# A change to a kernel

A Trainium2 kernel in Tile for eight cores. Each change is traced through the code before it is run; then its result is given, and at the end why.

## The inputs

From the reference program:

~~~python
D_MODEL = 1024
BATCH = 1
SEQ = 512
DEPTH = 2
GRID_W = 64
CTX_LEN = 256
HEAD_DIM = 64
ATTN_DIM = D_MODEL // 2
N_Q_HEADS = ATTN_DIM // HEAD_DIM
N_KV_HEADS = N_Q_HEADS // 4
Q_PER_KV = N_Q_HEADS // N_KV_HEADS
KV_DIM = N_KV_HEADS * HEAD_DIM
GMLP_DIM = D_MODEL - ATTN_DIM
GMLP_GROUP_DIM = 128
N_GMLP_GROUPS = GMLP_DIM // GMLP_GROUP_DIM
CHUNK = 128
MIX_DIM = ATTN_DIM + GMLP_DIM
IN_DIM = ATTN_DIM + 2 * KV_DIM + 2 * GMLP_DIM
FF_DIM = 4 * D_MODEL
Q_BLOCK = 128
ROPE_THETA = 10000.0
EPS = 1e-6
N_MOD = 6
kernel_name = "hybrid_gmlp_gqa_prefix_dit"
_drawn_inputs = setup_float32
def setup_float32(seed: int = 0) -> dict:
    key = jax.random.key(0)
    ks = jax.random.split(key, 17)
    f32 = jnp.float32
    nrm = lambda k, shape, s: (jax.random.normal(k, shape, f32) * s)
    gain = lambda k, shape: 1.0 + 0.02 * jax.random.normal(k, shape, f32)
    return {
        "x": nrm(ks[0], (BATCH, SEQ, D_MODEL), 1.0),
        "c": nrm(ks[1], (BATCH, D_MODEL), 1.0),
        "ctx": nrm(ks[2], (BATCH, CTX_LEN, D_MODEL), 1.0),
        "c_ctx": nrm(ks[3], (D_MODEL,), 1.0),
        "w_mod": nrm(ks[4], (DEPTH, D_MODEL, N_MOD * D_MODEL), D_MODEL ** -0.5),
        "b_mod": nrm(ks[5], (DEPTH, N_MOD * D_MODEL), 0.02),
        "norm1_g": gain(ks[6], (DEPTH, D_MODEL)),
        "w_in": nrm(ks[7], (DEPTH, D_MODEL, IN_DIM), D_MODEL ** -0.5),
        "q_norm_g": gain(ks[8], (DEPTH, HEAD_DIM)),
        "k_norm_g": gain(ks[9], (DEPTH, HEAD_DIM)),
        "gmlp_norm_g": gain(ks[10], (DEPTH, GMLP_DIM)),
        "w_spatial": nrm(ks[11], (DEPTH, N_GMLP_GROUPS, CHUNK, CHUNK), CHUNK ** -0.5),
        "b_spatial": gain(ks[12], (DEPTH, N_GMLP_GROUPS, CHUNK)),
        "w_out": nrm(ks[13], (DEPTH, MIX_DIM, D_MODEL), MIX_DIM ** -0.5),
        "norm2_g": gain(ks[14], (DEPTH, D_MODEL)),
        "w_ff1": nrm(ks[15], (DEPTH, D_MODEL, FF_DIM), D_MODEL ** -0.5),
        "w_ff2": nrm(ks[16], (DEPTH, FF_DIM, D_MODEL), FF_DIM ** -0.5),
    }
def setup_float32(seed=0):
    import zlib
    import numpy as np
    out = dict(_drawn_inputs(seed))
    spreads = {}
    factors = {'ctx': 3.367,
     'norm1_g': 4.145,
     'q_norm_g': 8.0,
     'k_norm_g': 8.0,
     'gmlp_norm_g': 7.095,
     'b_spatial': 7.271,
     'norm2_g': 2.863}
    for name, (base, spread) in spreads.items():
        noise = np.random.default_rng([zlib.crc32(name.encode()), seed]).standard_normal(out[name].shape)
        drawn = base * np.exp(spread * noise) if base else spread * noise
        out[name] = __import__('jax').numpy.asarray(drawn.astype(out[name].dtype))
    for name, factor in factors.items():
        out[name] = (out[name] * factor).astype(out[name].dtype)
    return out
def setup_inputs():
    return {k: jnp.asarray(v).astype(jnp.bfloat16) for k, v in setup_float32(0).items()}
~~~

## The kernel

This version passes the check below.

~~~python
import einops
import numpy as np
import concourse.bass as bass
from concourse import mybir
BF = mybir.dt.bfloat16
F32 = mybir.dt.float32
ACTF = mybir.ActivationFunctionType
ALU = mybir.AluOpType
AX = mybir.AxisListType
ALL = ("core_a", "core_b", "hbm")
GROUPS = [list(range(8))]
EPS = 1e-6
def input_shard_spec():
    return {
        "w_ff1": (None, None, ALL),
        "w_ff2": (None, ALL, None),
        "w_spatial": (None, ("core_a", "core_b"), None, None),
        "b_spatial": (None, ("core_a", "core_b"), None),
        "gmlp_norm_g": (None, ("core_a", "core_b")),
    }
class Dyn:
    def __init__(self, size, **start):
        self.size, self.start = size, start
class Ref:
    def __init__(self, tile, chain, ids, whole=False):
        self.tile, self.chain, self.ids, self.whole = tile, chain, ids, whole
    def _next(self, step, ids, whole=False):
        return Ref(self.tile, self.chain + [step], ids, self.whole or whole)
    def __getitem__(self, key):
        keys = key if isinstance(key, tuple) else (key,)
        whole = False
        plain = []
        for k in keys:
            if isinstance(k, (slice, int)):
                plain.append(k)
            else:
                whole = True
                plain.append(slice(0, k.size))
        dyn = any(isinstance(k, Dyn) for k in keys)
        def step(a, eng):
            if not dyn:
                return a[key]
            return a[tuple(bass.ds(k.start[eng], k.size) if isinstance(k, Dyn) else k for k in keys)]
        return self._next(step, self.ids[tuple(plain)], whole)
    def rearrange(self, pattern, **kw):
        return self._next(lambda a, eng: a.rearrange(pattern, **kw), einops.rearrange(self.ids, pattern, **kw))
    def unsqueeze(self, d):
        return self._next(lambda a, eng: a.unsqueeze(d), np.expand_dims(self.ids, d))
    def broadcast_to(self, shape):
        return self._next(lambda a, eng: a.broadcast_to(shape), np.broadcast_to(self.ids, shape))
    def real(self, eng=None):
        a = self.tile.real()
        for step in self.chain:
            a = step(a, eng)
        return a
    def mask(self):
        t = self.tile
        m = np.zeros(t.free, bool)
        if self.whole:
            m[:] = True
        else:
            m[np.unique(self.ids[0]) % t.free] = True
        first, last = self.ids.reshape(self.ids.shape[0], -1)[[0, -1], 0] // t.free
        return int(first), int(last), m
    @property
    def n(self):
        return int(np.prod(self.ids.shape[1:]))
class Tile:
    def __init__(self, prog, pool, shape, dt, name, tag, bufs):
        self.pool, self.shape, self.dt, self.name, self.tag, self.bufs = pool, shape, dt, name, tag, bufs
        self.psum = pool is prog.psum
        self.free = int(np.prod(shape[1:]))
        self.ap = None
        self.writes, self.reads, self.users = [], [], 0
        self.ids = np.arange(shape[0] * self.free, dtype=np.int32).reshape(shape)
    def __getitem__(self, key):
        return Ref(self, [], self.ids)[key] if key != slice(None) else Ref(self, [lambda a, eng: a[:]], self.ids)
    def real(self):
        if self.ap is None:
            kw = dict(name=self.name)
            if self.tag:
                kw.update(tag=self.tag, bufs=self.bufs)
            self.ap = self.pool.tile(self.shape, self.dt, **kw)
        return self.ap
class Op:
    def __init__(self, eng, emit, dur, lat):
        self.eng, self.emit, self.dur, self.lat = eng, emit, dur, lat
        self.deps, self.outs, self.tiles, self.banks = {}, [], set(), ()
        self.start = self.end = None
        self.xfer = 0.0
        self.load = False
        self.release = 0.0
        self.bias = 0.0
        self.ins = None
class Engine:
    def __init__(self, prog, name, nc_engine):
        self.prog, self.name, self.e = prog, name, nc_engine
    def __getattr__(self, method):
        def call(*args, **kw):
            return self.prog.record({self.name: getattr(self.e, method)}, method, args, kw)
        return call
class Choice:
    def __init__(self, *engines):
        self.engines = engines
    def tensor_copy(self, *args):
        return self.engines[0].prog.record(
            {e.name: e.e.copy if e.name == "ACT" else e.e.tensor_copy for e in self.engines}, "tensor_copy", args, {})
    def tensor_tensor(self, *args):
        return self.engines[0].prog.record({e.name: e.e.tensor_tensor for e in self.engines}, "tensor_tensor", args, {})
class Program:
    def __init__(self, tc, psum):
        self.tc, self.psum, self.ops = tc, psum, []
        self.bias, self.window, self.filler, self.look = 0.0, 5, None, 0.02
    def tile(self, pool, shape, dt, name, tag="", bufs=1):
        return Tile(self, pool, list(shape), dt, name, tag, bufs)
    def touch(self, op, ref, write):
        t = ref.tile
        lo, hi, m = ref.mask()
        op.tiles.add(t)
        for o, l, h, mm in t.writes + (t.reads if write else []):
            if o is not op and l <= hi and lo <= h and (mm & m).any():
                op.deps[o] = True
        (t.writes if write else t.reads).append((op, lo, hi, m))
    def cost(self, eng, method, refs, outs, kw):
        n = max([r.n for r in refs] or [1])
        if method == "dma_start":
            return 0.6
        if eng == "PE":
            return max(0.027, outs[0].n / 1900)
        if eng == "DVE":
            mode = 1.0
            if not any(r.tile.psum for r in refs):
                small = all(r.tile.dt == BF for r in refs)
                if method == "tensor_tensor" and small:
                    mode = 2.0
                if method in ("tensor_copy", "tensor_scalar", "memset"):
                    mode = 4.0 if small else 2.0
            elif method == "tensor_copy" and all(r.tile.dt == BF for r in refs):
                mode = 2.0
            if method == "reciprocal":
                mode = 0.15
            columns = sum(r.n == 1 for r in refs) if method in ("tensor_scalar", "scalar_tensor_tensor") else 0
            return 0.07 + n / 960 / mode + 0.058 * columns
        if eng == "ACT":
            slow = 0.0 if any(r.tile.psum for r in refs if r not in outs) else 0.038
            return 0.055 + n / 1200 + slow + (0.09 if "accum_out" in kw or isinstance(kw.get("scale"), Ref) else 0)
        return 0.03 + n / (1150 if method in ("tensor_copy", "memset") else 390)
    def record(self, engines, method, args, kw):
        refs = [a for a in list(args) + list(kw.values()) if isinstance(a, Ref)]
        outs = [kw["out"]] if "out" in kw else [args[0]]
        outs = [o for o in outs if isinstance(o, Ref)]
        if "accum_out" in kw:
            outs.append(kw["accum_out"])
        reads = [r for r in refs if not any(r is o for o in outs)]
        alts = {e: self.cost(e, method, refs, outs, kw) for e in engines}
        eng = min(alts, key=alts.get)
        def emit():
            real = [a.real(op.eng) if isinstance(a, Ref) else a for a in args]
            rkw = {k: (a.real(op.eng) if isinstance(a, Ref) else a) for k, a in kw.items()}
            return engines[op.eng](*real, **rkw)
        op = Op(eng, emit, alts[eng], 0.2 if eng == "PE" else 0.14)
        op.alts = alts
        if eng == "PE":
            op.cols, op.rows = outs[0].n, args[1].ids.shape[0]
            op.head = outs[0].tile.last_pe.head if kw.get("start") is False else op
        for r in reads:
            self.touch(op, r, False)
        op.banks = tuple({r.tile for r in reads if r.tile.psum})
        for o in outs:
            self.touch(op, o, True)
            if eng == "PE":
                last = getattr(o.tile, "last_pe", None)
                if last is not None:
                    op.deps[last] = True
                o.tile.last_pe = op
        op.bias = self.bias
        self.ops.append(op)
        return op
    def load(self, engine, out, in_, nbytes, after=None, paced=False, release=0.0):
        op = self.record({engine.name: engine.e.dma_start}, "dma_start", (), dict(out=out, in_=in_))
        op.xfer, op.lat, op.release = nbytes / 360e3, 1.5, release
        if after is not None:
            op.deps[after] = True
            op.after = after
        op.load = paced
        return op
    def exchange(self, emit, dst, src, nbytes):
        op = Op("Pool", emit, 0.1, 1.6)
        op.alts = {"Pool": 0.1}
        op.xfer = nbytes / 360e3
        self.touch(op, src, False)
        self.touch(op, dst, True)
        op.bias = self.bias
        self.ops.append(op)
        return op
    def order(self):
        ops = self.ops
        users = {op: [] for op in ops}
        for op in ops:
            for d in op.deps:
                users[d].append(op)
            for t in op.tiles:
                t.users += 1
        tail = {}
        for op in reversed(ops):
            tail[op] = min(op.alts.values()) + op.xfer + max([op.lat + tail[u] for u in users[op]] or [0])
        for op in ops:
            if op.eng == "PE" and op.head is not op:
                tail[op] = max(tail[op], tail[op.head] + 0.01)
        left = {op: len(op.deps) for op in ops}
        slots = {}
        free_at = {}
        dma_free = 0.0
        flight = []
        ready = {e: [] for e in ("PE", "DVE", "ACT", "Pool", "SP")}
        avail = {op: op.release for op in ops}
        for op in ops:
            if not left[op]:
                for e in op.alts:
                    ready[e].append(op)
        clock = {e: 0.0 for e in ready}
        done = []
        for op in ops:
            op.tagged = [t for t in op.tiles if t.tag]
        held = {}
        turns = {}
        columns = {}
        def pe_time(start, op):
            tick = int((start * 1.012 + 9.6) / 3.4133)
            rate = 1200.0
            if columns.get(tick - 1, 0) >= 3060:
                rate = 1950.0 if columns.get(tick - 2, 0) >= 3060 else 2400.0
            columns[tick] = columns.get(tick, 0) + op.cols * op.rows / 128
            return max(0.027, op.cols / rate)
        while any(ready.values()):
            best = None
            for e, lst in ready.items():
                cand = []
                now, s0 = clock[e], 1e9
                for op in lst:
                    s = avail[op]
                    if s < now:
                        s = now
                    if s > s0:
                        continue
                    for t in op.banks:
                        if t in turns:
                            for x, end in turns[t].items():
                                if x != e and end + 0.16 > s:
                                    s = end + 0.16
                    if len(op.alts) > 1 and not all(
                            s + op.alts[e] <= max(avail[op], clock[x]) + d for x, d in op.alts.items()):
                        continue
                    for t in op.tagged:
                        if t not in slots:
                            f = free_at.setdefault(t.tag, [0.0] * t.bufs)
                            s = max(s, min(f)) if f else 1e9
                    if op.load and len(flight) >= self.window:
                        s = max(s, flight[-self.window])
                    if s <= s0:
                        cand.append((s, op))
                        s0 = min(s0, s + self.look)
                if not cand or s0 >= 1e9:
                    continue
                s, op = max((c for c in cand if c[0] <= s0), key=lambda c: tail[c[1]] + c[1].bias)
                if best is None or s < best[0]:
                    best = (s, op, e)
            assert best is not None, "no instruction can start"
            s, op, op.eng = best
            op.dur = pe_time(s, op) if op.eng == "PE" else op.alts[op.eng]
            for e in op.alts:
                ready[e].remove(op)
            for t in op.tiles:
                if t.tag and t not in slots:
                    f = free_at[t.tag]
                    f.remove(min(f))
                    slots[t] = True
            if op.eng == "PE" and self.filler and clock["PE"] > 2.0:
                while s - clock["PE"] > 0.3:
                    f = Op("PE", self.filler, 0.0, 0.0)
                    f.cols, f.rows, f.start = 512, 128, clock["PE"]
                    f.dur = pe_time(f.start, f)
                    clock["PE"] = f.end = f.start + f.dur
                    done.append(f)
            op.start = s
            clock[op.eng] = s + op.dur
            for t in op.banks:
                turns.setdefault(t, {})[op.eng] = s + op.dur
            end = s + op.dur
            if op.xfer:
                begin = max(dma_free, end + (0.7 if op.eng != "Pool" else 0.1))
                dma_free = begin + op.xfer
                end = dma_free
            fin = end + (op.lat if op.xfer else 0)
            if op.load:
                flight.append(fin)
            op.end = fin
            done.append(op)
            for t in op.tiles:
                t.users -= 1
                t_end = held[t] = max(held.get(t, 0), fin)
                if t.tag and t.users == 0:
                    free_at[t.tag].append(t_end + 0.1)
            for u in users[op]:
                lat = 0.0 if op.xfer else op.lat
                if op.eng == "PE" and "PE" in u.alts:
                    lat = 0.0
                avail[u] = max(avail[u], fin + lat)
                left[u] -= 1
                if not left[u]:
                    for e in u.alts:
                        ready[e].append(u)
        self.done = sorted(done, key=lambda o: o.start)
        return self.done
    def emit(self):
        flight = []
        for op in self.order():
            op.ins = op.emit()
            if getattr(op, "after", None) is not None:
                self.sync(op.ins, op.after.ins)
            if op.load:
                if len(flight) >= self.window:
                    self.sync(op.ins, flight[-self.window])
                flight.append(op.ins)
    def sync(self, later, earlier):
        self.tc.add_manual_dep(
            later.ins, earlier.ins.name,
            mybir.DependencyInfo(mybir.DependencyClass.Sync, mybir.DependencyReason.DATA),
            reason="load window")
def rope_table():
    t = np.arange(512)
    inv = 10000.0 ** (-np.arange(16, dtype=np.float32) / 16)
    pos = np.stack([t // 64, t % 64], axis=1).astype(np.float32)
    ang = pos[:, :, None] * inv[None, None, :]
    cos, sin = np.cos(ang), np.sin(ang)
    c = np.stack([cos, cos], axis=2).reshape(512, 64)
    s = np.stack([-sin, sin], axis=2).reshape(512, 64)
    tab = np.stack([c, s], axis=1).reshape(2, 2, 128, 2, 64)
    both = np.stack([tab, tab[:, ::-1]])
    return np.ascontiguousarray(both.transpose(0, 3, 1, 2, 4, 5)).astype(np.float32)
def kernel(tc, ins, outs):
    nc = tc.nc
    with tc.sbuf_pool(name="const", bufs=1) as cp, tc.sbuf_pool(name="work", bufs=2) as wp, \
            tc.psum_pool(name="psB", bufs=1) as pb:
        body(tc, nc, ins, outs, cp, wp, pb)
def body(tc, nc, ins, outs, cp, wp, pb):
    prog = Program(tc, pb)
    V, S, G, T, SY = (Engine(prog, n, e) for n, e in (
        ("DVE", nc.vector), ("ACT", nc.scalar), ("Pool", nc.gpsimd), ("PE", nc.tensor), ("SP", nc.sync)))
    def ct(name, shape, dt=F32):
        return prog.tile(cp, shape, dt, name)
    def wt(tag, shape, dt=F32, bufs=2):
        return prog.tile(wp, shape, dt, tag, tag, bufs)
    VS, VG = Choice(V, S), Choice(V, G)
    def nbytes(ref):
        return ref.ids.size * (2 if ref.tile.dt == BF else 4)
    def p1(shape, dt=F32):
        return prog.tile(pb, shape, dt, "p1", "p1", 7)
    BIAS = dict(s00=-101.0, x00=-14.0, c00=-48.0, h00=10.0, h01=78.0, h02=164.0, u00=-43.0, q00=124.0, t00=38.0, g00=7.0, o00=93.0, f00=-43.0, n00=-203.0, q01=155.0, t01=195.0, g01=47.0, o01=150.0, f01=274.0, n01=135.0, q02=166.0, t02=7.0, g02=8.0, o02=-29.0, f02=-157.0, n02=-40.0, q10=12.0, t10=58.0, g10=-79.0, o10=-69.0, f10=76.0, n10=-47.0, q11=-198.0, t11=-129.0, g11=-250.0, o11=-193.0, f11=-53.0, n11=-287.0, q12=109.0, p00=-59.0, a00=-31.0, p01=127.0, a01=45.0, p02=-49.0, a02=-143.0, p10=-62.0, a10=-116.0, p11=-345.0, a11=-150.0, m00=-11.0, m10=35.0)
    def rank(stage, l, g):
        prog.bias = BIAS.get(f"{stage}{l}{g}", 0.0)
    nc.scalar.preload_act_table_set("natural_log_exp_and_others")
    ctab = nc.inline_tensor(rope_table(), name="rope_tab")
    cc_r = ct("cc_r", [16, 128], BF)
    prog.load(SY, cc_r[0:8], ins["c"][:, :].rearrange("o (k p) -> (o k) p", p=128), 4096)
    prog.load(S, cc_r[8:16], ins["c_ctx"][:].rearrange("(k p) -> k p", p=128), 4096)
    wmod = [prog.tile(cp, [128, 8, 768], BF, "wmod0", "wmod", 1)]
    pid_s = nc.sync.partition_id()
    wm = ins["w_mod"]
    def mod_src(l, col, n):
        return wm[l].rearrange("(k p) n -> p k n", p=128)[:, :, bass.ds(col + pid_s * n, n)]
    prog.load(SY, wmod[0][:, :, 0:256], mod_src(0, 0, 256), nbytes(wmod[0][:, :, 0:256]))
    x_buf = prog.tile(cp, [128, 8, 1024], BF, "x_tok", "wout", 1)
    x_tok = x_buf[0:16, 0:6, :]
    xv = ins["x"][:, :, :].rearrange("o (c s i) d -> (o s) i c d", c=4, s=8, i=16)
    cv = ins["ctx"][:, :, :].rearrange("o (c s i) d -> (o s) i c d", c=2, s=8, i=16)
    prog.load(SY, x_tok[:, 4:6, :], cv[bass.ds(pid_s, 1)].rearrange("o i c d -> (o i) c d"), nbytes(x_tok[:, 4:6, :]))
    prog.load(SY, x_tok[:, 0:4, :], xv[bass.ds(pid_s, 1)].rearrange("o i c d -> (o i) c d"), nbytes(x_tok[:, 0:4, :]))
    jg = pid_s // 2
    jk = pid_s // 4
    pid_v = nc.vector.partition_id()
    hv = (pid_v % 2) * 16
    hw = 16 - hv
    vec = ct("vec", [128, 128], BF)
    prog.load(S, vec[0:96, :], ins["b_mod"][:, :].rearrange("l (a p) -> (l a) p", p=128), nbytes(vec[0:96, :]), release=2.0)
    prog.load(S, vec[96:112, :], ins["norm1_g"][:, :].rearrange("l (a p) -> (l a) p", p=128), nbytes(vec[96:112, :]), release=2.0)
    ident = ct("ident", [128, 128], BF)
    G.memset(ident[:], 1.0)
    G.affine_select(out=ident[:], in_=ident[:], compare_op=ALU.is_equal, fill=0.0, base=0,
                    pattern=[[-1, 128]], channel_multiplier=1)
    ones = ct("ones", [128, 128], BF)
    V.memset(ones[:], 1.0 / 1024)
    zeros = ct("zeros", [128, 512], BF)
    G.memset(zeros[:], 0.0)
    idle = prog.tile(pb, [128, 512], F32, "idle")
    prog.filler = lambda: nc.tensor.matmul(idle[:].real(), ones[:].real(), zeros[:].real(), start=True, stop=True)
    rank("s", 0, 0)
    th = ct("th", [128, 16])
    pc = p1([128, 16], BF)
    T.transpose(pc[:], cc_r[:], ident[0:16, 0:16])
    cf = ct("cf", [128, 16])
    V.tensor_copy(cf[:], pc[:])
    V.tensor_scalar(th[:], cf[:], -40.0, None, ALU.max)
    S.activation(th[:], th[:], ACTF.Exp, scale=-1.0)
    S.activation(th[:], th[:], ACTF.Ln, bias=1.0)
    S.activation(th[:], th[:], ACTF.Exp, scale=-1.0)
    sc = ct("sc", [128, 2, 8], BF)
    V.tensor_tensor(sc[:].rearrange("p y k -> p (y k)"), th[:], cf[:], ALU.mult)
    prog.bias = 0.0
    win, win_u, wout = [], [], []
    wi = ins["w_in"]
    def load(dst, src, ev=None):
        prog.load(SY, dst, src, nbytes(dst), ev, paced=True)
    def load_in(l, ev=None):
        w = ct(f"win{l}", [128, 8, 384], BF)
        u = ct(f"wu{l}", [128, 8, 128], BF)
        src = wi[l].rearrange("(k p) n -> p k n", p=128)
        for i, (dst, col, n) in enumerate((
                (w[:, :, 320:384], 512 + jk * 64, 64), (w[:, :, 128:192], 640 + jk * 64, 64),
                (w[:, :, 192:320], jg * 128, 128), (w[:, :, 0:128], 1280 + jg * 128, 128),
                (u[:], 768 + jg * 128, 128))):
            prog.load(SY, dst, src[:, :, bass.ds(col, n)], 2 * nbytes(dst),
                      ev if l or i >= 3 else None, paced=l > 0)
        win.append(w); win_u.append(u)
    def load_out(l, ev=None):
        w = prog.tile(cp, [128, 8, 1024], BF, f"wout{l}", "wout", 1)
        src = ins["w_out"][l].rearrange("(k p) n -> p k n", p=128)
        for h in range(8):
            load(w[:, h:h + 1], src[:, h:h + 1], ev)
        wout.append(w)
    wf1 = [ct(f"wf1_{l}", [128, 8, 512], BF) for l in range(2)]
    wf2 = [ct(f"wf2_{l}", [128, 4, 1024], BF) for l in range(2)]
    def load_f1(l, ev=None):
        a = wf1[l]
        src = ins["w_ff1"][l].rearrange("(k p) n -> p k n", p=128)
        for h in range(4):
            load(a[:, 2 * h:2 * h + 2], src[:, 2 * h:2 * h + 2], ev)
    def load_f2(l, ev=None):
        c = wf2[l]
        src = ins["w_ff2"][l].rearrange("(k p) n -> p k n", p=128)
        for h in range(4):
            load(c[:, h:h + 1], src[:, h:h + 1], ev)
    def load_mod0(ev):
        for h in range(4):
            load(wmod[0][:, 2 * h:2 * h + 2, 256:768], mod_src(0, 2048, 512)[:, 2 * h:2 * h + 2], ev)
    def load_mod1(ev):
        w = prog.tile(cp, [128, 8, 768], BF, "wmod1", "wmod", 1)
        for h in range(4):
            load(w[:, 2 * h:2 * h + 2], mod_src(1, 0, 768)[:, 2 * h:2 * h + 2], ev)
        wmod.append(w)
    pid_a = nc.scalar.partition_id()
    hs = pid_a % 2
    own_other = (Dyn(16, DVE=hv, ACT=hs * 16), Dyn(16, DVE=hw, ACT=16 - hs * 16))
    def small(dst, src, release):
        prog.load(SY, dst, src, nbytes(dst), release=release)
    tab = ct("tab", [128, 2, 2, 2, 64])
    gq = ct("gq", [128, 2, 64], BF)
    gk = ct("gk", [128, 2, 64], BF)
    small(gq[:], ins["q_norm_g"][:, :].unsqueeze(0).broadcast_to([128, 2, 64]), 4.0)
    small(gk[:], ins["k_norm_g"][:, :].unsqueeze(0).broadcast_to([128, 2, 64]), 4.0)
    small(tab[:], ctab[bass.ds(pid_s % 2, 1)].rearrange("o p g s t d -> (o p) g s t d"), 4.0)
    wsp = ct("wsp", [128, 2, 128], BF)
    small(wsp[:], ins["w_spatial"][:, :, :, :].rearrange("l o p q -> p (l o) q"), 10.0)
    bsp = ct("bsp", [128, 2, 128], BF)
    small(bsp[:], ins["b_spatial"][:, :, :].rearrange("l o p -> o l p").broadcast_to([128, 2, 128]), 10.0)
    gng_r = ct("gng_r", [2, 128], BF)
    small(gng_r[:], ins["gmlp_norm_g"][:, :], 10.0)
    vec2 = ct("vec2", [16, 128], BF)
    small(vec2[:], ins["norm2_g"][:, :].rearrange("l (a p) -> (l a) p", p=128), 10.0)
    RM = [ct("RM0a", [128, 8, 4]), ct("RM0b", [128, 8, 8]), ct("RM1", [128, 8, 12])]
    H = [[[ct(f"H{b}_{g}_{q}", [128, 8, 128], BF) for q in range(2)] for g in range(3)] for b in range(2)]
    RX = [[ct(f"RX{l}_{g}", [128, 16, 16], BF) for g in range(3 if l == 0 else 2)] for l in range(2)]
    RF = [[ct(f"RF_{g}_{q}", [128, 8, 128], BF) for q in range(2)] for g in range(3)]
    shared = [t[:].real() for t in RM + sum(H[0] + H[1] + RF, []) + RX[0] + RX[1] + [wf1[0], wf2[0]]]
    with tc.collective(replica_groups=GROUPS, shared_outs=shared, sems=54) as cc:
        sems = iter(cc.sems)
        def send(dst, src, **kw):
            s = next(sems)
            def emit():
                d = dst.real()
                ins = cc.remote_dma_broadcast_einops(d, src.real(), remote_sem=s, **kw)
                cc.wait_inc(s, ins, acquire=[d])
            prog.exchange(emit, dst, src, nbytes(dst))
        def ag(dst, src):
            send(dst, src, repeat="R p f -> S p R f")
        def a2a(dst, src):
            send(dst, src, rearrange="R p S f -> S p R f")
        vecT = ct("vecT", [128, 128])
        gng = ct("gng", [128, 2])
        M = [ct(f"M{l}", [128, 6, 8, 2]) for l in range(2)]
        A = [ct(f"A{l}", [128, 2, 8, 2]) for l in range(2)]
        def mod_send(l, b0, b1, rm):
            n = b1 - b0
            ps = p1([128, n, 2])
            for b in range(n):
                for k in range(8):
                    T.matmul(ps[:, b, :], wmod[l][:, k, (b0 + b) * 128:(b0 + b + 1) * 128], sc[:, :, k], start=(k == 0), stop=(k == 7))
            mp = ct(f"mp{l}_{b0}", [128, 2 * n])
            ev = VS.tensor_copy(mp[:], ps[:].rearrange("p b y -> p (b y)"))
            ag(rm[:], mp[:])
            return ev
        def mod_recv(l, f0, f1, rm, norms):
            m = M[l]
            m2 = m[:].rearrange("p a k y -> p (a k) y")[:, f0:f1]
            V.tensor_tensor(m2, rm[:].rearrange("p r (b y) -> p (r b) y", y=2), vecT[:, l * 48 + f0:l * 48 + f1].unsqueeze(2).broadcast_to([128, f1 - f0, 2]), ALU.add)
            for n in norms:
                gcol = vecT[:, 96 + n * 16 + l * 8:96 + n * 16 + l * 8 + 8]
                V.scalar_tensor_tensor(A[l][:, n], m[:, 1 + 3 * n], 1.0, gcol.unsqueeze(2).broadcast_to([128, 8, 2]), ALU.add, ALU.mult)
        rank("s", 0, 0)
        load_in(0, mod_send(0, 0, 2, RM[0]))
        rank("x", 0, 0)
        X = [ct(f"X{g}", [128, 8, 32]) for g in range(3)]
        for g in (2, 0, 1):
            px = p1([128, 8, 32], BF)
            for k in range(8):
                for e in range(2):
                    T.transpose(px[:, k, e * 16:e * 16 + 16], x_tok[:, 2 * g + e, k * 128:(k + 1) * 128], ident[0:16, 0:16])
            VS.tensor_copy(X[g][:], px[:])
        pv = p1([128, 112], BF)
        T.transpose(pv[:], vec[0:112, :], ident[0:112, 0:112])
        VS.tensor_copy(vecT[:, 0:112], pv[:])
        def bk(a):
            return a.unsqueeze(2).broadcast_to(list(a.ids.shape) + [32])
        def ln_exp(dst, src, scale):
            S.activation(dst, src, ACTF.Ln, bias=EPS, scale=scale)
            S.activation(dst, dst, ACTF.Exp, scale=-0.5)
        def rstd_of(g):
            sq = wt("sq", [128, 8, 32], BF)
            S.activation(sq[:], X[g][:], ACTF.Square)
            ss = p1([128, 32])
            for k in range(8):
                T.matmul(ss[:], ones[:], sq[:, k, :], start=(k == 0), stop=(k == 7))
            rs = wt("rs", [128, 32], bufs=3)
            ln_exp(rs[:], ss[:], 1.0)
            return rs
        def norm_send(l, n, g, hb, scaled=None):
            y = 1 if g == 2 else 0
            rs = None if scaled else rstd_of(g)
            t = wt("nt", [128, 8, 32])
            if scaled is None:
                VG.tensor_tensor(t[:], X[g][:], bk(A[l][:, n, :, y]), ALU.mult)
            for q in range(2):
                k = slice(4 * q, 4 * q + 4)
                if scaled is None:
                    VG.tensor_tensor(t[:, k], t[:, k], rs[:].unsqueeze(1).broadcast_to([128, 4, 32]), ALU.mult)
                else:
                    VG.tensor_tensor(t[:, k], scaled[:, k], bk(A[l][:, n, k, y]), ALU.mult)
                hs_ = wt("hsend", [128, 4, 32], BF, bufs=4)
                ev = VG.tensor_tensor(hs_[:], t[:, k], bk(M[l][:, 3 * n, k, y]), ALU.add)
                ag(H[hb][g][q][:], hs_[:].rearrange("p k t -> p (k t)"))
            return ev
        TC, TS = [], []
        def tables(l):
            tcl = ct(f"TC{l}", [128, 3, 4, 64])
            tsl = ct(f"TS{l}", [128, 2, 4, 64])
            gs = wt("gains", [128, 2, 64])
            gw = wt("gains_sw", [128, 2, 64])
            V.tensor_scalar(gs[:, 0], gq[:, l], 0.125, None, ALU.mult)
            V.tensor_copy(gs[:, 1], gk[:, l])
            a, b = (t[:].rearrange("p e (a b f) -> p (e a) b f", a=2, b=2) for t in (gs, gw))
            for h in range(2):
                VG.tensor_copy(b[:, :, h], a[:, :, 1 - h])
            for e in range(2):
                VG.tensor_copy(tcl[:, 2, 2 * e:2 * e + 2], gs[:, e].unsqueeze(1).broadcast_to([128, 2, 64]))
            for dst, gg, t in ((tcl, gs, 0), (tsl, gw, 1)):
                for e in range(2):
                    src = tab[:, :, :, t] if e else tab[:, :, 0, t].unsqueeze(2).broadcast_to([128, 2, 2, 64])
                    G.tensor_tensor(dst[:, 0:2, 2 * e:2 * e + 2], src,
                                    gg[:, e].unsqueeze(1).unsqueeze(1).broadcast_to([128, 2, 2, 64]), ALU.mult)
            TC.append(tcl); TS.append(tsl)
        wsT = ct("wsT", [128, 2, 128], BF)
        def late_consts():
            for ll in range(2):
                pw = p1([128, 128], BF)
                T.transpose(pw[:], wsp[:, ll, :], ident[:])
                VS.tensor_copy(wsT[:, ll, :], pw[:])
            pg = p1([128, 2], BF)
            T.transpose(pg[:], gng_r[:], ident[0:2, 0:2])
            VS.tensor_copy(gng[:], pg[:])
            pg = p1([128, 16], BF)
            T.transpose(pg[:], vec2[:], ident[0:16, 0:16])
            VS.tensor_copy(vecT[:, 112:128], pg[:])
        cidx = {2: 0, 0: 2, 1: 4}
        kT, Vt, qT = [], [], []
        for l in range(2):
            k_ = ct(f"kT{l}", [65, 6, 128], BF)
            v_ = ct(f"V{l}", [128, 6, 65], BF)
            G.memset(k_[64:65], 1.0)
            G.memset(v_[:, :, 64:65], 1.0)
            kT.append(k_); Vt.append(v_)
            qT.append(ct(f"qT{l}", [65, 3, 2, 128], BF))
        MS = [[ct(f"MS{l}_{g}", [128, 2, 8, 16], BF) for g in range(3 if l == 0 else 2)] for l in range(2)]
        HPs = {}
        def repack(l, g):
            HP = wt("HP", [128, 2, 8, 128], BF, bufs=3)
            for q in range(2):
                Hg = H[0][g][q][:].rearrange("p r (k t) -> p r k t", k=4)
                for e, off in enumerate(own_other):
                    ev = VS.tensor_copy(HP[:, e, 4 * q:4 * q + 4].rearrange("p k (r t) -> p r k t", r=8), Hg[:, :, :, off])
            HPs[l, g] = HP
            return ev
        def qkv(l, g, hasq):
            HP, w = HPs[l, g], win[l]
            pz = p1([128, 6, 64])
            for e in range(2):
                for k in range(8):
                    if e == 0:
                        if hasq:
                            o, r = pz[:, 1:5], w[:, k, 128:384].rearrange("p (b d) -> p b d", d=64)
                        else:
                            o, r = pz[:, 1:5:3], w[:, k, 128:384].rearrange("p (b d) -> p b d", d=64)[:, 0:4:3]
                    else:
                        o, r = pz[:, 0:6:5], w[:, k, 128:384].rearrange("p (b d) -> p b d", d=64)[:, 0:4:3]
                    T.matmul(o, HP[:, e, k, :], r, start=(k == 0), stop=(k == 7))
            q0 = 0 if hasq else 2
            z = wt("z", [128, 4, 64])
            rs = wt("rsk", [128, 4])
            junk = wt("junk", [128, 64], BF)
            VS.tensor_copy(z[:, q0:], pz[:, 2 + q0:])
            for e in range(q0, 4):
                S.activation(junk[:], z[:, e], ACTF.Square, accum_out=rs[:, e:e + 1])
            ln_exp(rs[:, q0:], rs[:, q0:], 1.0 / 64)
            VS.tensor_copy(Vt[l][:, cidx[g]:cidx[g] + 2, 0:64], pz[:, 0:2])
            t1 = wt("t1", [128, 4, 64])
            V.tensor_tensor(t1[:, q0:], z[:, q0:], TC[l][:, g, q0:], ALU.mult)
            if g != 2:
                t2 = wt("t2", [128, 4, 64])
                zz = z[:, q0:].rearrange("p e (a b f) -> p (e a) b f", a=2, b=2)
                to = t2[:, q0:].rearrange("p e (a b f) -> p (e a) b f", a=2, b=2)
                tt = TS[l][:, g, q0:].rearrange("p e (a b f) -> p (e a) b f", a=2, b=2)
                for b in range(2):
                    VG.tensor_tensor(to[:, :, b], zz[:, :, 1 - b], tt[:, :, b], ALU.mult)
                VG.tensor_tensor(t1[:, q0:], t1[:, q0:], t2[:, q0:], ALU.add)
            qk = wt("qk", [128, 4, 64], BF)
            V.tensor_tensor(qk[:, q0:], t1[:, q0:], rs[:, q0:].unsqueeze(2).broadcast_to([128, 4 - q0, 64]), ALU.mult)
            pt = p1([64, 2, 128], BF)
            for e in (2, 3):
                T.transpose(pt[:, 3 - e, :], qk[:, e, :], ident[:])
            VS.tensor_copy(kT[l][0:64, cidx[g]:cidx[g] + 2, :], pt[:])
            if hasq:
                pt = p1([64, 2, 128], BF)
                for e in range(2):
                    T.transpose(pt[:, e, :], qk[:, e, :], ident[:])
                VS.tensor_copy(qT[l][0:64, g], pt[:])
        def gmlp(l, g):
            HP = HPs[l, g]
            pgu = p1([128, 256])
            for k in range(8):
                T.matmul(pgu[:, 0:128], HP[:, 0, k, :], win[l][:, k, 0:128], start=(k == 0), stop=(k == 7))
            for k in range(8):
                T.matmul(pgu[:, 128:256], win_u[l][:, k, :], HP[:, 0, k, :], start=(k == 0), stop=(k == 7))
            sg = wt("sg", [128, 256])
            S.activation(sg[:], pgu[:], ACTF.Square)
            V.scalar_tensor_tensor(sg[:], sg[:], 1.0 / 0.044715, pgu[:], ALU.add, ALU.mult)
            V.tensor_scalar(sg[:], sg[:], -590.0, None, ALU.max)
            S.activation(sg[:], sg[:], ACTF.Exp, scale=-2.0 * 0.7978845608028654 * 0.044715)
            S.activation(sg[:], sg[:], ACTF.Ln, bias=1.0)
            S.activation(sg[:], sg[:], ACTF.Exp, scale=-1.0)
            gu = wt("gu", [128, 2, 128])
            V.tensor_tensor(gu[:].rearrange("p a f -> p (a f)"), sg[:], pgu[:], ALU.mult)
            st = wt("st", [128, 6])
            V.bn_stats(st[:], gu[:, 0])
            mv = wt("mv", [128, 2])
            V.bn_aggr(mv[:], st[:])
            ln_exp(mv[:, 1:2], mv[:, 1:2], 1.0)
            gn = wt("gn", [128, 128], BF)
            V.tensor_scalar(gn[:], gu[:, 0], mv[:, 0:1], mv[:, 1:2], ALU.subtract, ALU.mult)
            pm = p1([128, 128])
            T.matmul(pm[:], gn[:], wsT[:, l, :], start=True, stop=True)
            tm = wt("tm", [128, 128])
            V.scalar_tensor_tensor(tm[:], pm[:], gng[:, l:l + 1], bsp[:, l, :], ALU.mult, ALU.add)
            VG.tensor_tensor(MS[l][g][:, 1], tm[:].rearrange("p (s i) -> p s i", s=8), gu[:, 1].rearrange("p (s i) -> p s i", s=8), ALU.mult)
        def attn_max(l, g):
            cut = (0, 2) if g == 2 else (0, 2, 6) if l else (0, 4, 6)
            nb = len(cut) - 1
            mx = wt("mx", [128, 2, 2], BF)
            for hd in range(2):
                for b in range(nb):
                    ps = p1([128, (cut[b + 1] - cut[b]) * 128])
                    T.matmul(ps[:], qT[l][0:64, g, hd, :], kT[l][0:64, cut[b]:cut[b + 1], :].rearrange("p c t -> p (c t)"), start=True, stop=True)
                    V.tensor_reduce(mx[:, b, hd:hd + 1], ps[:], AX.X, ALU.max, negate=True)
            if nb == 2:
                V.tensor_tensor(mx[:, 0], mx[:, 0], mx[:, 1], ALU.min)
            pr = p1([65, 2, 128], BF)
            for hd in range(2):
                T.transpose(pr[64:65, hd, :], mx[:, 0, hd:hd + 1], ident[:])
            VS.tensor_copy(qT[l][64:65, g], pr[64:65])
        def attn_out(l, g):
            nk = 2 if g == 2 else 6
            PT = wt("PT", [128, 6, 2, 128], BF)
            for b in range(0, nk, 2):
                ps = p1([128, 2, 256])
                for c in range(2):
                    T.matmul(ps[:, c, :], kT[l][:, b + c, :], qT[l][:, g].rearrange("p h t -> p (h t)"), start=True, stop=True)
                S.activation(PT[:, b:b + 2].rearrange("p c h t -> p (c h t)"), ps[:].rearrange("p c t -> p (c t)"), ACTF.Exp)
            po = p1([128, 2, 65])
            for hd in range(2):
                for c in range(nk):
                    T.matmul(po[:, hd, :], PT[:, c, hd, :], Vt[l][:, c, :], start=(c == 0), stop=(c == nk - 1))
            sm = wt("sm", [128, 2])
            V.reciprocal(sm[:], po[:, :, 64])
            o = wt("o", [128, 2, 64], BF)
            V.tensor_tensor(o[:], po[:, :, 0:64], sm[:].unsqueeze(2).broadcast_to([128, 2, 64]), ALU.mult)
            pot = p1([128, 128], BF)
            T.transpose(pot[:], o[:].rearrange("p h d -> p (h d)"), ident[:])
            VS.tensor_copy(MS[l][g][:, 0], pot[:].rearrange("p (s i) -> p s i", s=8))
        def mix_send(l, g, t):
            a2a(RX[l][g][:, 8 * t:8 * t + 8], MS[l][g][:, t])
        def outproj(l, g, t):
            y = 1 if g == 2 else 0
            rx = RX[l][g][:, 8 * t:8 * t + 8].rearrange("p (j h) i -> p j h i", h=2)
            py = p1([128, 8, 32])
            for n in range(8):
                for j in range(4):
                    T.matmul(py[:, n, :], wout[l][:, 4 * t + j, n * 128:(n + 1) * 128], rx[:, j], start=(j == 0), stop=(j == 3))
            d = wt("yt", [128, 8, 32])
            V.tensor_tensor(d[:], py[:], bk(M[l][:, 2, :, y]), ALU.mult)
            V.tensor_tensor(X[g][:], X[g][:], d[:], ALU.add)
            if t:
                return
            return norm_send(l, 1, g, 1)
        def pieces(l, g):
            return ((0, 4), (4, 6), (6, 8)) if (l, g) == (1, 1) else ((0, 4), (4, 8))
        def part(t, a, b, w=32, rows=slice(0, 128)):
            flat = t[rows].rearrange("p r f -> p (r f)") if len(t.shape) == 3 else t[rows].rearrange("p r n t -> p (r n t)")
            return flat[:, a % 4 * 8 * w:a % 4 * 8 * w + (b - a) * 8 * w].rearrange("p (r f) -> p r f", r=8)
        def ff(l, g):
            y = 1 if g == 2 else 0
            Hg = [H[1][g][q][:].rearrange("p r (k t) -> p r k t", k=4) for q in range(2)]
            h1 = wt("h1", [128, 4, 256], BF)
            for m in range(4):
                pf = p1([128, 256])
                for k in range(8):
                    T.matmul(pf[:], wf1[l][:, k, m * 128:(m + 1) * 128], Hg[k // 4][:, :, k % 4, :], start=(k == 0), stop=(k == 7))
                rl = wt("rl", [128, 256], BF)
                S.activation(rl[:], pf[:], ACTF.Relu)
                V.tensor_tensor(h1[:, m], rl[:], rl[:], ALU.mult)
            for np_ in range(4):
                if np_ % 2 == 0:
                    FS = wt("FS", [128, 8, 4, 32], BF, bufs=4)
                for ni in range(2):
                    n = np_ * 2 + ni
                    pf = p1([128, 256])
                    for k in range(4):
                        T.matmul(pf[:], wf2[l][:, k, n * 128:(n + 1) * 128], h1[:, k, :], start=(k == 0), stop=(k == 3))
                    a, b = next(p for p in pieces(l, g) if p[0] <= n < p[1])
                    o = part(FS, a, b).rearrange("p s (n t) -> p s n t", t=32)[:, :, n - a, :]
                    i = pf[:].rearrange("p (s t) -> p s t", s=8)
                    gate = M[l][:, 5, n, y:y + 1]
                    if np_ % 2 == ni:
                        S.activation(o, i, ACTF.Copy, scale=gate)
                    else:
                        V.tensor_scalar(o, i, gate, None, ALU.mult)
                for a, b in pieces(l, g):
                    if b == 2 * np_ + 2:
                        a2a(part(RF[g][a // 4], a, b), part(FS, a, b))
        def ff_sum(g, a, b):
            pr = p1([128, b - a, 32])
            src = part(RF[g][a // 4], a, b)
            for r in range(8):
                T.matmul(pr[:].rearrange("p n t -> p (n t)"), ident[:], src[:, r, :], start=(r == 0), stop=(r == 7))
            return pr
        def vector_sum(g, a, b):
            src = RF[g][a // 4][:]
            acc = wt("yt", [128, 8, 32])
            two = acc[:].rearrange("p k t -> p (k t)").rearrange("p (r f) -> p r f", r=2)
            VG.tensor_tensor(two, src[:, 0:2], src[:, 2:4], ALU.add)
            VG.tensor_tensor(two, two, src[:, 4:6], ALU.add)
            VG.tensor_tensor(two, two, src[:, 6:8], ALU.add)
            for r in range(2):
                VG.tensor_tensor(X[g][:, a:b], X[g][:, a:b], acc[:, 4 * r:4 * r + 4], ALU.add)
        SUMS = (0, 1)
        def next_norm(l, g):
            for a, b in pieces(l, g):
                if g in SUMS:
                    vector_sum(g, a, b)
                    continue
                V.tensor_tensor(X[g][:, a:b], X[g][:, a:b], ff_sum(g, a, b)[:], ALU.add)
            norm_send(l + 1, 0, g, 0)
        def room(g, a, b, r):
            t = (wf1, wf2)[g][0]
            flat = t[r].rearrange("p a f -> p (a f)")
            return flat[:, a % 4 * 1024:a % 4 * 1024 + (b - a) * 1024].rearrange("p (r f) -> p r f", r=8)
        def finish(l, g):
            ov = outs[0][:, :, :].rearrange("o (c s i) f -> o c i s f", c=4, s=8, i=16)
            xo = wt("xo", [64, 512], BF, bufs=1)
            for a, b in pieces(l, g):
                q = a // 4
                r = slice(q * 32, q * 32 + 32)
                n = b - a
                xb = wt("xb", [128, 4, 32], BF)
                V.tensor_tensor(xb[:, 0:n], X[g][:, a:b], ff_sum(g, a, b)[:], ALU.add)
                px = p1([64, n, 128], BF)
                for k in range(n):
                    T.transpose(px[r, k, :], xb[:, k, :], ident[:])
                piece = xo[r, a % 4 * 128:a % 4 * 128 + n * 128]
                VS.tensor_copy(piece, px[r].rearrange("p a f -> p (a f)"))
                ag(room(g, a, b, r), piece)
                for e in range(2):
                    prog.load(SY if e else S, ov[0, 2 * g + e, :, :, a * 128:b * 128],
                              room(g, a, b, slice(q * 32 + e * 16, q * 32 + (e + 1) * 16)), 32768 * n)
        rank("c", 0, 0)
        mod_recv(0, 0, 16, RM[0], [0])
        rank("x", 0, 0)
        scaled = {}
        for g in (2, 0, 1):
            scaled[g] = wt(("t1", "t2", "yt")[g], [128, 8, 32])
            VG.tensor_tensor(scaled[g][:], X[g][:], rstd_of(g)[:].unsqueeze(1).broadcast_to([128, 8, 32]), ALU.mult)
        for g in (2, 0, 1):
            rank("h", 0, g)
            norm_send(0, 0, g, 0, scaled[g])
        rank("u", 0, 0)
        tables(0)
        late_consts()
        def mix(l, g):
            rank("t", l, g)
            attn_max(l, g)
            rank("a", l, g)
            attn_out(l, g)
            mix_send(l, g, 0)
            rank("g", l, g)
            gmlp(l, g)
            mix_send(l, g, 1)
        for g in (2, 0, 1):
            rank("q", 0, g)
            ev = repack(0, g)
            qkv(0, g, True)
            if g == 2:
                mix(0, 2)
        prog.bias = 0.0
        load_mod0(ev)
        load_out(0, ev); load_f1(0, ev); load_f2(0, ev)
        rank("m", 0, 0)
        mod_send(0, 2, 6, RM[1])
        for g in (0, 1):
            mix(0, g)
        prog.bias = 0.0
        mod_recv(0, 16, 48, RM[1], [1])
        for g in (2, 0, 1):
            rank("o", 0, g)
            rank("p", 0, g)
            outproj(0, g, 1)
            rank("o", 0, g)
            ev = outproj(0, g, 0)
        prog.bias = 0.0
        load_mod1(ev); load_in(1, ev); load_f1(1, ev); load_f2(1, ev); load_out(1, ev)
        tables(1)
        for g in (2, 0, 1):
            rank("f", 0, g)
            ff(0, g)
        rank("m", 1, 0)
        mod_send(1, 0, 6, RM[2])
        mod_recv(1, 0, 48, RM[2], [0, 1])
        for g in (2, 0, 1):
            rank("n", 0, g)
            next_norm(0, g)
            rank("q", 1, g)
            repack(1, g)
            qkv(1, g, g != 2)
        for g in (0, 1):
            mix(1, g)
        for g in (0, 1):
            rank("o", 1, g)
            rank("p", 1, g)
            outproj(1, g, 1)
            rank("o", 1, g)
            outproj(1, g, 0)
        for g in (0, 1):
            rank("f", 1, g)
            ff(1, g)
        for g in (0, 1):
            rank("n", 1, g)
            finish(1, g)
        with tc.manual_schedule():
            prog.emit()
~~~

## The check

Each version is built for the chip and then run in the instruction-level simulator with its race detector on. The run must end, and the outputs must be finite and agree with the reference within bounds. A version can fail by a data race, a semaphore race, a deadlock, NaN or inf, wrong values, a read of memory that it has not written, or a refusal by the build. The simulator fills memory that was never written with NaN and refuses most reads of bytes that still belong to an earlier tile. Tile gives a tile its slot at its first write; tiles of one tag take their slots in the order in which the code first writes them, while other ready work may be reordered; a deadlock over slots is found when the kernel is built.

## Change 1, to the kernel above

~~~diff
--- before.py
+++ after.py
@@ -583,12 +583,15 @@
         cidx = {2: 0, 0: 2, 1: 4}
         kT, Vt, qT = [], [], []
         for l in range(2):
-            k_ = ct(f"kT{l}", [65, 6, 128], BF)
+            k_ = ct(f"kT{l}", [128, 6, 128], BF)
+            q_ = ct(f"qT{l}", [128, 3, 2, 128], BF)
+            G.memset(k_[64:128], 0.0)
+            G.memset(q_[64:128], 0.0)
             v_ = ct(f"V{l}", [128, 6, 65], BF)
             G.memset(k_[64:65], 1.0)
             G.memset(v_[:, :, 64:65], 1.0)
             kT.append(k_); Vt.append(v_)
-            qT.append(ct(f"qT{l}", [65, 3, 2, 128], BF))
+            qT.append(q_)
         MS = [[ct(f"MS{l}_{g}", [128, 2, 8, 16], BF) for g in range(3 if l == 0 else 2)] for l in range(2)]
         HPs = {}
         def repack(l, g):
@@ -677,7 +680,7 @@
             for hd in range(2):
                 for b in range(nb):
                     ps = p1([128, (cut[b + 1] - cut[b]) * 128])
-                    T.matmul(ps[:], qT[l][0:64, g, hd, :], kT[l][0:64, cut[b]:cut[b + 1], :].rearrange("p c t -> p (c t)"), start=True, stop=True)
+                    T.matmul(ps[:], qT[l][:, g, hd, :], kT[l][:, cut[b]:cut[b + 1], :].rearrange("p c t -> p (c t)"), start=True, stop=True)
                     V.tensor_reduce(mx[:, b, hd:hd + 1], ps[:], AX.X, ALU.max, negate=True)
             if nb == 2:
                 V.tensor_tensor(mx[:, 0], mx[:, 0], mx[:, 1], ALU.min)
~~~

### Trace

**1. Hunks in order.**
- Hunk 1: `k_` grows from `[65, 6, 128]` to `[128, 6, 128]`. `q_` of `[128, 3, 2, 128]` replaces the 65-row `qT{l}`. Two Pool memsets zero rows 64 to 127 of both, the existing `G.memset(k_[64:65], 1.0)` follows, and `qT.append(q_)` keeps the list.
- Hunk 2: the score matmul of `attn_max` takes all 128 rows of `qT[l]` and `kT[l]` instead of `0:64`. Its output `ps` (tag `p1`, 7 slots) keeps its shape. No semaphore, tag or column index changes.
- The unedited lines of `attn_out`, `kT[l][:, b + c, :]` and `qT[l][:, g]`, now span 128 rows instead of 65.

**2. Space.** Free size is 6*128*2 = 1536 bytes per partition for each tile, before and after. The allocator reserves a tile's bytes on all partitions, so SBUF use per partition does not grow.

**3. Who writes each row of `kT[l]` before it is read?** Rows 0 to 63 come from `VS.tensor_copy(kT[l][0:64, cidx[g]:cidx[g] + 2, :], pt[:])`. Row 64 is set to 0.0 and then to 1.0. Rows 65 to 127 are set to 0.0.

Can the two Pool memsets swap in the reordering scheduler? In `touch`, the second write has lo=hi=64 and a full mask. The first has rows 64 to 127 and a full mask. The test `l <= hi and lo <= h and (mm & m).any()` holds, so `op.deps` orders 1.0 after 0.0. Tile orders the same overlap when the instructions are emitted. Row 64 ends at 1.0.

**4. Who writes each row of `qT[l]`?** Rows 0 to 63 for group g come from `VS.tensor_copy(qT[l][0:64, g], pt[:])` under `hasq`. Rows 64 to 127 come from the memset over all 3*2*128 columns. Row 64 of group g is later replaced by `VS.tensor_copy(qT[l][64:65, g], pr[64:65])`. Layer 1, g=2 has no q rows 0 to 63, but `mix(1, g)` runs for g in (0, 1) only, so those bytes are never read.

**5. Does row 64 spoil the maximum?** First trip, l=0, g=2: cut is (0, 2), nb=1, hd=0. The matmul contracts 128 rows: 64 real products, then row 64 as q=0.0 times k=1.0, then 63 products 0*0. The score is unchanged. hd=1 is alike.

Could the negated maximum already be in row 64? The copy to `qT[l][64:65, g]` consumes `pr`, which consumes `mx` for both heads, so it follows every reduction and every score matmul of that (l, g). The matmul reads are also recorded in `t.reads`, giving an explicit write-after-read edge. Each (l, g) runs once and columns are separate per g, so no earlier group has filled this row.

Middle trip, l=0, g=0: cut (0, 4, 6), outputs of 512 and 256 fp32, at most one 2 KiB bank. Chunks 0 to 5 have been written by g=2, 0 and 1. Last trip, l=1, g=1: cut (0, 2, 6) gives 256 and 512. All finite and the same values as before.

**6. The wider read in `attn_out`.** It adds 63 rows of 0*0. Row 64 still gives -max times 1.0. Could any of rows 65 to 127 be NaN fill? Both memsets cover `64:128` and all columns. The matmul's full-row reference overlaps them, which places a dependency on Pool. The row-64 copy also follows the q memset through write-after-write, so a late zero cannot erase the maximum.

**7. Operand legality.** Both operands start at partition 0 with K=128, the size of the array; the moving side is at most 512 columns. The memsets start at partition 64 and cover 64 rows of SBUF, which Pool may write. Dtype stays BF. The `start=True, stop=True` flags are untouched, so accumulation state in the banks does not alter.

**8. Neighbours and schedule.** Four extra Pool memsets cost about 0.03 + 768/1150 = 0.70 µs each in the model, ahead of or between sends. `op.rows` becomes 128 for the score matmuls, so `pe_time` may count more activity and shift starts. Can the shift deadlock the tags? `order()` admits a tile only when `free_at` has a slot. Emission follows that order, and no new tagged tile appears. A greedy order could in principle get stuck at `assert best is not None`; nothing printed points there, though the full schedule cannot be formed by hand. Send order across cores comes from the same program on each core.

**9. Weighing.** The riskiest new access is the first `attn_max` read of `qT` rows 64 to 127. `G.memset(q_[64:128], 0.0)` closes it, with the overlap test in `touch` ordering it. Only the reshuffled schedule leaves a small remainder of doubt. The forecast is a pass.

Verdict before the run: it passes the check (chance of passing: 92 in 100).

### Result

The version read memory that it had not written, or went out of bounds.

~~~text
concourse.bass_interp.WorkerFailure: Worker process crashed during simulation: 1 (exit code 1), 2 (exit code 1), 3 (exit code 1), 4 (exit code 1), 5 (exit code 1), 6 (exit code 1), 7 (exit code 1)
Worker 1 raised RuntimeError: Attempt to read data for sbuf tensor zeros_173 (id: 45) accessed memory that's uninitialized
(The other workers' errors are in this exception's `raised`, and on stderr.)
~~~

## Trying a fix

The message names worker 1, reading `zeros`, SBUF tile id 45, before it was written. Only `prog.filler` reads it, and `order()` inserts those matmuls without recorded reads. So `G.memset(zeros[:], 0.0)` has no users and a tail of only 0.475, and ready Pool work goes first. Identity, `k_` and `v_` work took about 0.14 + 0.36 + 1.40 + 0.07 = 1.97 µs. The change adds four memsets of 0.70, moving the `zeros` memset to about 4.8. The `cc_r` load ends near 0.6 + 0.7 + 1.5 = 2.8; after its transpose the PE clock exceeds 2.0, and the next gap admits a filler near 2.9. `emit()` follows start times. The repair must order the write before any filler. DVE is idle early; an edge to that first transpose records the need. `ones`, the other filler operand, is already written early on DVE.

~~~diff
--- before.py
+++ after.py
@@ -392,5 +392,5 @@
     V.memset(ones[:], 1.0 / 1024)
     zeros = ct("zeros", [128, 512], BF)
-    G.memset(zeros[:], 0.0)
+    fill = V.memset(zeros[:], 0.0)
     idle = prog.tile(pb, [128, 512], F32, "idle")
     prog.filler = lambda: nc.tensor.matmul(idle[:].real(), ones[:].real(), zeros[:].real(), start=True, stop=True)
@@ -398,5 +398,5 @@
     th = ct("th", [128, 16])
     pc = p1([128, 16], BF)
-    T.transpose(pc[:], cc_r[:], ident[0:16, 0:16])
+    T.transpose(pc[:], cc_r[:], ident[0:16, 0:16]).deps[fill] = True
     cf = ct("cf", [128, 16])
     V.tensor_copy(cf[:], pc[:])
~~~

The DVE memset costs about 0.2 µs in the model and starts beside the `ones` memset, long before 2.8. The new edge places it before the `cc_r` transpose, expected to be the first PE operation, so the fillers follow it. No tile, slot or semaphore is added, and SBUF bytes stay the same. The remaining risk is that the four Pool memsets shift the greedy schedule into a different fault that this crash hid; that weighs little. Chance of passing: 89 in 100.

The patched version passed the check.

The run confirms that with the write placed early the check passes; it was not run on a chip. The patch cures the fault: the edge makes `order()` place the first transpose after the `zeros` memset, and fillers need a PE clock above 2.0. The fillers are then emitted after that memset, and Tile can order their reads after it. The move to DVE and the edge were not tested apart. The edge guards only while that transpose is the first PE operation; the filler test in `order()` is another place. All of change 1 is kept.

## Why change 1 failed

Memory must be written before it is read; that rule comes from the message and the stated check. Tile can order a read after a write only where the write is emitted first, and `emit()` follows the start times of `order()`. A filler `Op` has empty `deps` and does not go through `record` or `touch`, so before the change only the modelled time of the `zeros` memset on Pool kept it ahead.

By the code only the checker objects: fillers write `idle`, an own PSUM tile that nothing reads.

The trace in hindsight. Step 8 went wrong. It priced the four memsets correctly, but said "shift starts" only of the larger `op.rows` in `pe_time`, and of the shift it asked only about deadlock and send order. The filler branch, `f = Op("PE", self.filler, 0.0, 0.0)`, was visited by no step. Comparing the tail of `G.memset(zeros[:], 0.0)` with those of the new memsets on the same engine would have shown it sliding by about 2.8 µs past the bare `clock["PE"] > 2.0`. The patched version takes that memset off Pool and gives it a recorded user.

Step 9 named the `qT` rows as the riskiest access; that one was indeed closed. Steps 3, 4 and 6, which decide who writes rows 64 to 127, hold.

To carry over. When instructions are added to an engine in a self-scheduled kernel, look for emitted work that bypasses dependency recording, such as fillers, and check that its inputs' writers still come first in the emission order rather than by a fixed clock threshold.
